# A change to a kernel

A Trainium2 kernel in raw Bass. Each change is traced through the code before it is run; then its result is given, and at the end why.

## The inputs

From the reference program:

~~~python
D_MODEL = 1024
BATCH = 1
SEQ = 256
DEPTH = 1
MIX_WIDTH = D_MODEL
PLE_DIM = 256
DA_WIDTH = MIX_WIDTH // 2
DA_HEADS = 4
DA_V_DIM = DA_WIDTH // DA_HEADS
DA_HEAD_DIM = DA_V_DIM // 2
ROT_DIM = DA_HEAD_DIM // 4
ROPE_THETA = 500000.0
Q_BLOCK = 128
HG_WIDTH = MIX_WIDTH - DA_WIDTH
HG_HEADS = 4
HG_KEY_DIM = HG_WIDTH // HG_HEADS
HG_VAL_DIM = HG_WIDTH // HG_HEADS
CHUNK = 64
D_FF = 2816
CONV_WIDTH = 3
EPS = 1e-6
IN_SPLIT_SIZES = (
    DA_HEADS * 2 * DA_HEAD_DIM,
    DA_HEADS * 2 * DA_HEAD_DIM,
    DA_HEADS * DA_V_DIM,
    HG_HEADS * HG_KEY_DIM,
    HG_HEADS * HG_KEY_DIM,
    HG_HEADS * HG_KEY_DIM,
    HG_HEADS * HG_VAL_DIM,
    HG_HEADS * HG_VAL_DIM,
)
IN_COLS = sum(IN_SPLIT_SIZES)
IN_SPLIT_POINTS = tuple(int(c) for c in np.cumsum(IN_SPLIT_SIZES)[:-1])
HEAD_DIM = 64
FOX_HEADS = 8
DSA_HEADS = 8
IDX_HEADS = 8
IDX_DIM = 32
TOPK_MAX = 256
ROPE_FRACTION = 4
N_SUBLAYERS = 3
NORM_EPS = 1e-6
FOX_WIDTH = FOX_HEADS * HEAD_DIM
def setup_inputs(seed=0):
    out = dict(first_inputs(seed))
    for name, value in second_inputs(seed + 1).items():
        if name != "x":
            out[name + "_2"] = value
    return out
def setup_inputs(seed=0):
    import zlib
    import numpy as np
    out = dict(_drawn_inputs(seed))
    spreads = {}
    factors = {'lam_q1': 8.0,
     'lam_k2': 2.871,
     'hg_lb_gamma': 3.599,
     'hg_norm_g': 2.838,
     'ffn_conv_b': 5.91,
     'norm_ple_g': 7.328,
     'ada_b_2': 3.561,
     'norm_g_2': 4.03,
     'fox_f_bias_2': 64.0,
     'fox_qk_g_2': 8.0,
     'dsa_qk_g_2': 8.0}
    for name, (base, spread) in spreads.items():
        noise = np.random.default_rng([zlib.crc32(name.encode()), seed]).standard_normal(out[name].shape)
        drawn = base * np.exp(spread * noise) if base else spread * noise
        out[name] = jnp.asarray(drawn.astype(out[name].dtype))
    for name, factor in factors.items():
        out[name] = (out[name] * factor).astype(out[name].dtype)
    return out
~~~

## The kernel

This version passes the check below. Parts that the changes do not touch are left out, as marked.

~~~python
from contextlib import ExitStack
import numpy as np
import concourse.bass as bass
from concourse import mybir
ALU = mybir.AluOpType
ACT = mybir.ActivationFunctionType
F32 = mybir.dt.float32
F32R = mybir.dt.float32r
I32 = mybir.dt.int32
AXX = mybir.AxisListType.X
P = 128
S = 256
TT = S // P
D = 1024
# ... lines 15 to 20 stand in the diff
TOPK = S // 4
LAMBDA_INIT = 0.2
THETA = 500000.0
IN1, OUT1, FFN1, PLE, PGATE = 0, 16, 20, 53, 54
FFN2, IN2, BRANCH, OUT2, FFN3, CHUNKS = 58, 91, 110, 114, 118, 151
RING = 3
# ... lines 27 to 37 left out
ROWS_B = [("ada_b", 72), ("norm_g", 24), ("c", 8), ("gamma", 16), ("foxg", 2), ("dsag", 2)]
# ... lines 39 to 45 left out
COL_B, NROW_B = offsets(ROWS_B)
# ... lines 47 to 78 left out
def two_blocks(nc, A, out):
    with ExitStack() as ctx:
# ... lines 81 to 85 left out
        def sem(name):
            if name not in sems:
                sems[name] = ctx.enter_context(nc.semaphore(name))
            return sems[name]
        raw = [sb(f"raw{r}", [2048]) for r in range(RING)]
        whi = [sb(f"whi{r}", [2048], F32R) for r in range(RING)]
        wlo = [sb(f"wlo{r}", [2048], F32R) for r in range(RING)]
        adacc = sb("adacc", [512])
        xT = sb("xT", [KT, S])
        hh = sb("hh", [KT, S], F32R)
        hl = sb("hl", [KT, S], F32R)
# ... lines 97 to 103 left out
        colsB = sb("colsB", [NROW_B])
        modT = sb("modT", [72])
# ... lines 106 to 109 left out
        ones = sb("ones", [P])
# ... lines 111 to 118 left out
        def region():
            at = [0]
            def take(*shape):
                n = int(np.prod(shape))
                v = scr[:, at[0]:at[0] + n]
                at[0] += n
                assert at[0] <= SCR, at[0]
                if len(shape) == 2:
                    return v.rearrange("p (a b) -> p a b", b=shape[1])
                if len(shape) == 3:
                    return v.rearrange("p (a b c) -> p a b c", b=shape[1], c=shape[2])
                if len(shape) == 4:
                    return v.rearrange("p (a b c d) -> p a b c d", b=shape[1], c=shape[2], d=shape[3])
                return v
# ... lines 133 to 135 left out
        psW = psX[:, 0:3, :]
        psS = psX[:, 3, :]
# ... lines 138 to 145 left out
        def colB(name, k=0, n=1):
            return colsB[:, COL_B[name] + k:COL_B[name] + k + n]
        eps, zero, one, nlam = (small[:, i:i + 1] for i in range(4))
        halfpi = small[:, 4:5]
# ... lines 150 to 153 left out
        condT = small[:, 32:40]
        ffb = small[0:8, 40:41]
        gmx, gex = small[:, 41:49], small[:, 48:64]
        take = region()
# ... lines 158 to 164 left out
        take = region()
# ... lines 166 to 172 left out
        AT = lf.rearrange("p (t h) s -> p t h s", t=TT)
# ... lines 174 to 180 left out
        hn_sq = at_qk[0].rearrange("p (h s) -> p h s", h=8)[:, 0:4]
        hn_rt = at_qk[0].rearrange("p (h s) -> p h s", h=8)[:, 4:8]
        hn_of = at_qk[1].rearrange("p (h s) -> p h s", h=8)[:, 0:4]
# ... lines 184 to 190 stand in the diff
        dkT, ikT, iqT = take(S), take(S), take(2, S)
        dvt2, iwt = take(TT, 64), take(TT, 8)
        gaS, gbS = take(KT, S), take(KT, S)
        Fc = take(S)
        m_sq, m_rt, m_xn = take(512), take(512), take(512)
        m_p = [take(384) for _ in range(2)]
        m_w = [take(384) for _ in range(2)]
# ... lines 198 to 205 left out
        def chunk_src(w, c0, cols=256):
            return w.rearrange("(k p) n -> p k n", p=P)[:, :, c0:c0 + cols]
        def kview(buf, k):
            return buf[:, :].rearrange("p (k n) -> p k n", k=k)
        sp_, pe_ = nc.sync, nc.tensor
        @block.sync
        def _(sp):
            def load(b, srcs, i=0):
                if b >= RING:
                    sp.wait_ge(sem("lo_ready"), b - 2 + 3 * i)
                for n, (dst, src) in enumerate(srcs):
                    sp.dma_start(dst, src).then_inc(sem(f"raw{b % 3}"), 16)
# ... lines 218 to 225 stand in the diff
            sp.dma_start(con[:, :], A["consts"]).then_inc(sem("con_loaded"), 16)
            n = 0
            rows = {
                "conv_w": A["ffn_conv_w"][0].rearrange("j (k p) -> (j k) p", p=P),
                "conv_b": A["ffn_conv_b"][0].rearrange("(k p) -> k p", p=P),
                "norm_mix": A["norm_mix_g"][0].rearrange("(k p) -> k p", p=P),
                "norm_ffn": A["norm_ffn_g"][0].rearrange("(k p) -> k p", p=P),
# ... lines 233 to 240 left out
            for table, at, dst in ((ROWS_A, COL_A, rowsA), (ROWS_B, COL_B, rowsB)):
                for name, cnt in table:
                    if name in rows:
                        sp.dma_start(dst[at[name]:at[name] + cnt, :], rows[name]).then_inc(small_load, 16)
            for name, key in (("foxg", "fox_qk_g_2"), ("dsag", "dsa_qk_g_2")):
                a = COL_B[name]
                for half in range(2):
                    sp.dma_start(rowsB[a:a + 2, 64 * half:64 * half + 64], A[key][0]).then_inc(small_load, 16)
            load(0, cols(0, A["w_in"][0], IN1_COLS[0][1]))
            sp.dma_start(posi[:, 0, :].bitcast(I32), A["positions"][0].partition_broadcast(P)).then_inc(sem("pos_loaded"), 16)
            for j in (1, 2):
                sp.dma_start(posi[:, j, :].bitcast(I32), A["positions_2"][0].partition_broadcast(P)).then_inc(sem("pos_loaded"), 16)
            for j, name in enumerate(("lam_q1", "lam_k1", "lam_q2", "lam_k2")):
                sp.dma_start(lamr[:, j, :], A[name][0].partition_broadcast(P)).then_inc(sem("pos_loaded"), 16)
            sp.dma_start(ffb, A["fox_f_bias_2"].rearrange("a h -> h a")).then_inc(sem("pos_loaded"), 16)
            load(1, cols(1, A["w_in"][0], IN1_COLS[1][1]))
            sp.dma_start(ptok, A["p"][0, 0].rearrange("(t p) d -> p t d", p=P)).then_inc(sem("p_loaded"), 16)
            for j in range(2, 16):
# ... lines 259 to 309 stand in the diff
                if what == "misc":
                    load(n, [(kview(raw[n % 3], KT)[:, :, at:at + w], chunk_src(wi, c, w)) for at, c, w in MISC[c0]])
                else:
                    load(n, cols(n, wi, c0))
            for j in range(4):
                w = A["w_br_fox_2" if j % 2 == 0 else "w_br_dsa_2"][0]
                load(BRANCH + j, [(kview(raw[(BRANCH + j) % 3], 4), chunk_src(w, 512 * (j // 2), 512))])
# ... lines 317 to 320 left out
            for t in range(TT):
                sp.wait_ge(sem("out_ready"), t + 1)
                sp.dma_start(o_v[:, t, :], xtok[:, t, :]).then_inc(sem("stored"), 16)
            sp.wait_ge(sem("stored"), 32)
        def raw_count(b, i=0):
            extra = sum(len(MISC[m]) - 1 for m in range(2) if b >= IN2 + 6 + m and (b - IN2 - 6 - m) % 3 == 0)
            return 16 * (b // 3 + 1 + extra) + 16 * i
        @block.scalar
        def _(act):
            a_ = nc.scalar
            def hi(b, i=0):
                if b >= CHUNKS:
                    return
                act.wait_ge(sem(f"raw{b % 3}"), raw_count(b, i))
                if b >= RING:
                    act.wait_ge(sem("wt_used"), b - 2 + 3 * i)
                a_.copy(whi[b % 3][:, :], raw[b % 3][:, :]).then_inc(sem("hi_ready"), 1)
            def norm(m, need, p, shift):
                act.wait_ge(sem("x_ready"), need)
                for half in range(2):
                    v = slice(4 * half, 4 * half + 4)
                    a_.activation(nb[:, v, :], xT[:, v, :], ACT.Square).then_inc(sem("sq_ready"), 1)
                act.wait_ge(sem("mean_ready"), m + 1)
                a_.activation(rootv[:, :], psS[:, 0:S], ACT.Sqrt, bias=eps).then_inc(sem("root_ready"), 1)
                if p is None:
                    return
                for k in range(KT):
                    act.wait_ge(sem("hs_ready"), KT * p + k + 1)
# ... lines 349 to 357 left out
            a_.copy(pTh[:, :, :], psW[:, 2, :].rearrange("p (k s) -> p k s", k=2)).then_inc(sem("p_hi"), 1)
            act.wait_ge(sem("reduced"), 1)
            a_.activation(trig[:, :, 1, :], red, ACT.Sin).then_inc(sem("act_set"), 1)
            a_.activation(kr, red, ACT.Abs).then_inc(sem("act_set"), 1)
            act.wait_ge(sem("act_set"), 2)
            a_.activation(trig[:, :, 0, :], kr, ACT.Sin, bias=halfpi, scale=-1.0).then_inc(sem("act_set"), 1)
            act.wait_ge(sem("cols_ready"), 1)
            a_.activation(condT, colB("c", 0, 8), ACT.Silu).then_inc(sem("act_set"), 1)
            act.wait_ge(sem("gam_ready"), 1)
            a_.activation(gex, gex, ACT.Exp).then_inc(sem("act_set"), 1)
            act.wait_ge(sem("lam_ready"), 2)
            a_.activation(lamt[:, 2:4], lamt[:, 0:2], ACT.Exp).then_inc(sem("act_set"), 1)
# ... lines 370 to 398 left out
            def head_norm(tag, src, step, o_ready, per_half):
                for half in range(2):
                    act.wait_ge(sem(o_ready), per_half * (half + 1))
                    a_.activation(hn_sq[:, 2 * half:2 * half + 2, :], src(half), ACT.Square).then_inc(sem(f"{tag}_sq"), 1)
# ... lines 403 to 428 left out
            def ffn(b, f, glu):
                def gate(nb_, i, first):
                    hi(nb_ + 2, i)
                    if glu:
                        act.wait_ge(sem("conv_ready"), FSTEP * f + 1 + i + first)
                    else:
                        act.wait_ge(sem("wt_used"), nb_ + 1 + 3 * i)
                    if f > 0 or first:
                        act.wait_ge(sem("actf_ready"), FSTEP * f + i + first)
                    if glu:
                        a_.activation(f_g, f_t, ACT.Gelu).then_inc(sem("ge_ready"), 1)
                    else:
                        a_.activation(f_g, psW[:, 0, :].rearrange("p (a s) -> p a s", a=2), ACT.Silu).then_inc(sem("ge_ready"), 1)
                def down(nb_, i, first):
                    hi(nb_ + 2, i)
                    act.wait_ge(sem("actf_ready"), FSTEP * f + 1 + i + first)
                    act.wait_ge(sem("wt_used"), nb_ + 1 + 3 * i)
                    a_.copy(oh[:, 0:2, :], f_a).then_inc(sem("fhi_ready"), 1)
                gate(b, 0, 0)
# ... lines 448 to 465 stand in the diff
                hi(b + 34)
            norm(1, 6, 1, lambda k: zero)
            a_.preload_act_table(ACT.Gelu)
            ffn(FFN1, 0, True)
            norm(2, 8, 2, lambda k: zero)
            hi(PLE + 2)
            for j in range(4):
                hi(PGATE + j + 2)
                act.wait_ge(sem("wt_used"), PGATE + j + 1)
                if j >= 2:
                    act.wait_ge(sem("x_ready"), 8 + j - 1)
                a_.activation(f_s[:, j % 2, :], psW[:, j % 3, :], ACT.Sigmoid).then_inc(sem("pg_sig"), 1)
# ... lines 478 to 482 left out
            def head_rms(n, width, post=None):
# ... lines 484 to 486 left out
                a_.activation(m_rt[:, 0:width], psS[:, 0:width], ACT.Sqrt, bias=eps).then_inc(sem("m_root"), 1)
            for j, (what, c0) in enumerate(IN2_COLS):
# ... lines 489 to 506 left out
                elif what == "fv":
                    a_.copy(fvt[:, :, c0 - 1024:c0 - 768], two).then_inc(sem("in2_read_act"), 1)
# ... lines 509 to 517 left out
            def softmax_heads(tag, base):
# ... lines 519 to 531 left out
                for c in range(2):
                    act.wait_ge(sem(f"{tag}_pv"), 4 * c + 4)
                    dst = slice(4 * base + 2 * c, 4 * base + 2 * c + 2)
                    a_.copy(oh[:, dst, :], psA[:, 2 + c, :].rearrange("p (a s) -> p a s", a=2)).then_inc(sem(f"{tag}_ohi"), 1)
# ... lines 536 to 545 left out
            for c in range(2):
                hi(BRANCH + 2 * c + 2)
                hi(BRANCH + 2 * c + 3)
                for t in range(2):
                    act.wait_ge(sem("mg_ready"), 2 * c + t + 1)
                    k = 4 * c + 2 * t
                    a_.copy(hh[:, k:k + 2, :], mg).then_inc(sem("mg_hi"), 1)
# ... lines 553 to 562 left out
        def _(dve):
            v_ = nc.vector
            chain = [0, 0, 0]
            def link(ins):
                chain[0] += 1
                ins.then_inc(sem("dve_link"), 1)
                dve.wait_ge(sem("dve_link"), chain[0] + chain[1] * chain[2])
            def lo(b, i=0):
                if b >= CHUNKS:
                    return
                dve.wait_ge(sem("hi_ready"), b + 1 + 3 * i)
                v_.tensor_tensor(wlo[b % 3][:, :], raw[b % 3][:, :], whi[b % 3][:, :].bitcast(F32),
                                 ALU.subtract).then_inc(sem("lo_ready"), 1)
            def norm(m, p, gain, shift):
                dve.wait_ge(sem("root_ready"), m + 1)
                link(v_.reciprocal(rstd[:, :], rootv[:, :]))
                def low(k):
                    dve.wait_ge(sem("hhi_ready"), KT * p + k + 1)
                    v_.scalar_tensor_tensor(hl[:, k, :], nb[:, k, :], shift(k), hh[:, k, :].bitcast(F32),
                                            ALU.add, ALU.subtract).then_inc(sem("hlo_ready"), 1)
                for k in range(KT):
                    dst, s = (nb, "hs_ready") if p is not None else (xT, "x_ready")
                    v_.scalar_tensor_tensor(dst[:, k, :], xT[:, k, :], gain(k), rstd[:, :],
                                            ALU.mult, ALU.mult).then_inc(sem(s), 1)
                    if p is not None and k:
                        low(k - 1)
                if p is not None:
                    low(KT - 1)
            v_.memset(ones1k[:, :], 1.0 / D)
            v_.memset(ones128[:, :], 1.0 / P)
# ... lines 593 to 600 stand in the diff
            v_.tensor_copy(colsB[:, :], psS[:, P:P + NROW_B]).then_inc(sem("cols_ready"), 1)
            dve.wait_ge(sem("x_tr"), 1)
            v_.tensor_copy(xT[:, 0:4, :], accv[:, 0:4, :]).then_inc(sem("x_ready"), 1)
            dve.wait_ge(sem("x_copy"), 1)
            dve.wait_ge(sem("cols_ready"), 1)
            v_.tensor_scalar(subg, colA("subln"), 1.0 - LAMBDA_INIT, None, ALU.mult).then_inc(sem("x_ready"), 1)
# ... lines 607 to 630 left out
            c1 = 6.28125
# ... lines 632 to 637 left out
            for j in range(2):
                v_.tensor_tensor_reduce(lamp[:, j, :], lamr[:, 2 * j, :], lamr[:, 2 * j + 1, :], 1.0, 0.0,
                                        ALU.mult, ALU.add, lamt[:, j:j + 1]).then_inc(sem("lam_ready"), 1)
            dve.wait_ge(sem("act_set"), 5)
# ... lines 642 to 645 left out
            v_.tensor_scalar(omlb, lb, -1.0, 1.0, ALU.mult, ALU.add).then_inc(sem("lb_ready"), 1)
            dve.wait_ge(sem("act_set"), 6)
# ... lines 648 to 677 left out
            def diffs(n):
# ... lines 679 to 689 left out
                B = LEVELS[n - 1]
                H = B // 2
                q, k = (qk[n % 2][:, i, :].rearrange("p (r b s) -> p r b s", r=8, s=B) for i in range(2))
                def rows(x, off):
                    return x.rearrange("p h t s -> p (h t) s")[:, :, off:off + P].rearrange("p r (b s) -> p r b s", s=B)
                f0, f1, b0 = rows(Ef, 0), rows(Ef, 1), rows(Eb, 0)
                nb_ = P // B
# ... lines 697 to 703 left out
            def scaled(n):
# ... lines 705 to 711 left out
                B = LEVELS[n - 1]
# ... lines 713 to 720 left out
            def place(n):
                dve.wait_ge(sem("lev_mm"), n + 1)
                for t in range(TT):
                    src = psA[:, 2 * (n % 2) + t, :].rearrange("p (h s) -> p h s", h=4)
                    if n == 0:
                        dst = AT[:, t, :, P * (1 - t):P * (1 - t) + P]
                    else:
                        dst = AT[:, t, :, P * t:P * t + P]
# ... lines 729 to 798 left out
            for j in range(4):
# ... lines 800 to 802 left out
                v_.tensor_tensor(x, x, psW[:, j % 3, :].rearrange("p (a s) -> p a s", a=2), ALU.add).then_inc(sem("x_ready"), 1)
            gatep = psW[:, 0, :].rearrange("p (a s) -> p a s", a=2)
            upp = psW[:, 1, :].rearrange("p (a s) -> p a s", a=2)
            def conv(f, nb_, i, first):
                dve.wait_ge(sem("wt_used"), nb_ + 1 + 3 * i)
                if first:
                    dve.wait_ge(sem("ge_ready"), FSTEP * f + i + first)
                for t in range(2):
                    def tap(j):
                        if isinstance(i, int):
                            return colsA[:, 22 * j + 2 * (i + first) + t:22 * j + 2 * (i + first) + t + 1]
                        return colsA[:, bass.ds(2 * i + (22 * j + 2 * first + t), 1)]
                    ft = f_t[:, t, :]
                    link(v_.tensor_scalar(ft, gatep[:, t, :], tap(1), tap(3), ALU.mult, ALU.add))
# ... lines 817 to 846 stand in the diff
                if f > 0 or first:
                    dve.wait_ge(sem("flo_ready"), FSTEP * f + i + first)
                v_.tensor_tensor(f_a, f_g, upp, ALU.mult).then_inc(sem("actf_ready"), 1)
            def hidden_lo(f, i, first):
# ... lines 851 to 896 stand in the diff
                        x = xT[:, 4 * c:4 * c + 4, :]
                        v_.tensor_tensor(x, x, accv[:, 4 * c:4 * c + 4, :], ALU.add).then_inc(sem("x_ready"), 1)
                else:
                    for k in range(KT):
# ... lines 901 to 907 stand in the diff
                lo(PGATE + j + 2)
                dve.wait_ge(sem("pg_sig"), j + 1)
                dve.wait_ge(sem("wt_used"), PLE + 1)
                v = slice(2 * j, 2 * j + 2)
# ... lines 912 to 927 stand in the diff
            def normed(n):
                what = IN2_COLS[n][0]
# ... lines 930 to 932 left out
                gain = {"fq": foxg_q, "fk": colB("foxg", 1), "dq": dsag_q, "misc": colB("dsag", 1)}[what]
                dst = {"fq": fqT, "fk": fkT, "dq": dqT}.get(what)
                dst = dkT if dst is None else dst[:, 2 * (n % 2):2 * (n % 2) + 2, :].rearrange("p a s -> p (a s)")
                v_.scalar_tensor_tensor(dst, psW[:, n % 3, 0:w], gain, m_rt[:, 0:w], ALU.mult, ALU.mult).then_inc(sem("in2_read_dve"), 1)
            for j, (what, c0) in enumerate(IN2_COLS):
# ... lines 938 to 940 left out
                if (what, c0) == ("misc", 1):
                    dve.wait_ge(sem("wt_used"), IN2 + j + 1)
                    v_.tensor_scalar(lgs[0][0:8, :], psA[0:8, 0, 0:S], ffb, None, ALU.add).then_inc(sem("ff_x"), 1)
# ... lines 944 to 976 left out
            def out_lo(tag, base):
                for c in range(2):
                    dve.wait_ge(sem(f"{tag}_ohi"), c + 1)
                    dst = slice(4 * base + 2 * c, 4 * base + 2 * c + 2)
# ... lines 981 to 1010 left out
            for c in range(2):
# ... lines 1012 to 1014 left out
                for t in range(2):
# ... lines 1016 to 1020 left out
                    if c or t:
                        dve.wait_ge(sem("mg_hi"), 2 * c + t)
                        dve.wait_ge(sem("mg_lo"), 2 * c + t)
                    v_.tensor_tensor(mg, ga, gb, ALU.add).then_inc(sem("mg_ready"), 1)
                    dve.wait_ge(sem("mg_hi"), 2 * c + t + 1)
                    dve.wait_ge(sem("mg_ready"), 2 * c + t + 1)
                    v_.tensor_tensor(hl[:, k:k + 2, :], mg, hh[:, k:k + 2, :].bitcast(F32),
                                     ALU.subtract).then_inc(sem("mg_lo"), 1)
            for j in range(4):
                lo(OUT2 + j + 2)
                dve.wait_ge(sem("wt_used"), OUT2 + j + 1)
                for t in range(2):
                    k = 2 * j + t
# ... lines 1034 to 1040 stand in the diff
                pe.wait_ge(sem("lo_ready"), b + 1 + 3 * i)
            def mm3(dst, ws, w, xh, xl, start, stop):
                wh, wl = (w(kview(b, ws[1])) for b in (whi[ws[0] % 3], wlo[ws[0] % 3]))
                pe.matmul(dst, wh, xh, start=start, stop=False, skip_group_check=True)
                pe.matmul(dst, wh, xl, start=False, stop=False, skip_group_check=True)
                return pe.matmul(dst, wl, xh, start=False, stop=stop, skip_group_check=True)
# ... lines 1047 to 1051 left out
            def gemm(b, bank, xh, xl, i=0, first=None, done="wt_used"):
                have(b, i)
                for t in range(2):
                    for k in range(KT):
                        if first is not None and t == 0:
                            pe.wait_ge(sem("hlo_ready"), KT * first + k + 1)
                        ins = mm3(bank[:, 256 * t:256 * t + 256], (b, KT), lambda w: w[:, k, P * t:P * t + P],
                                  xh[:, k, :], xl[:, k, :], k == 0, k == KT - 1)
                ins.then_inc(sem(done), 1)
# ... lines 1061 to 1079 left out
            pe.transpose(psS[:, 0:NROW_A], rowsA[0:NROW_A, :], ident[0:NROW_A, 0:NROW_A]).then_inc(sem("ada_sum"), 1)
            pe.transpose(psS[:, P:P + NROW_B], rowsB[0:NROW_B, :], ident[0:NROW_B, 0:NROW_B]).then_inc(sem("cols_tr"), 1)
# ... lines 1082 to 1132 left out
            for n in range(4):
# ... lines 1134 to 1136 left out
                pe.matmul(psW[:, n % 3, :], rotA, x, start=True, stop=True).then_inc(sem("rot1"), 1)
# ... lines 1138 to 1170 left out
            for j in range(4):
                if j == 3:
                    pe.wait_ge(sem("x_ready"), 3)
                gemm(OUT1 + j, psW[:, j % 3, :], oh, ol)
            def down(b, i, f, first):
                have(b, i)
                pe.wait_ge(sem("flo_ready"), FSTEP * f + i + first)
                for o in range(KT):
# ... lines 1179 to 1193 stand in the diff
                for a in range(4):
# ... lines 1195 to 1223 stand in the diff
                for k in range(2):
                    ins = mm3(accv[:, o, :], (PLE, 2), lambda w: w[:, k, P * o:P * o + P], pTh[:, k, :], pTl[:, k, :],
                              o % 2 == 0 and k == 0, k == 1)
            ins.then_inc(sem("wt_used"), 1)
            mean(2)
            for j in range(4):
# ... lines 1230 to 1237 stand in the diff
                pe.wait_ge(sem("m_sq"), n + 1)
                if n:
                    pe.wait_ge(sem("m_root"), n)
                pe.matmul(psS[:, 0:w], mean64, m_sq[:, 0:w], start=True, stop=True).then_inc(sem("m_mean"), 1)
            for j, (what, c0) in enumerate(IN2_COLS):
# ... lines 1243 to 1281 left out
            def softmax_heads(tag, score, v_of, prev):
# ... lines 1283 to 1289 left out
                for h in range(8):
# ... lines 1291 to 1302 left out
                    rows = slice(64 * (h % 2), 64 * (h % 2) + 64)
                    t = h // 2
                    dst = psA[rows, 2 + t // 2, 256 * (t % 2):256 * (t % 2) + 256]
# ... lines 1306 to 1308 left out
            def fox_score(h, bank):
                r = slice(64 * (h % 2), 64 * (h % 2) + 64)
                for qt in range(2):
                    w = P * (qt + 1)
                    dst = bank[:, P * qt:P * qt + w]
# ... lines 1314 to 1344 left out
            for j in range(4):
                b, c, br = BRANCH + j, j // 2, j % 2
                have(b)
                if c:
                    pe.wait_ge(sem("mg_lo"), 2)
# ... lines 1350 to 1354 left out
                ins.then_inc(sem("wt_used"), 1)
            pe.wait_ge(sem("mg_lo"), 4)
            for j in range(4):
# ... lines 1358 to 1364 stand in the diff
                    ins = pe.transpose(psA[:, 2 * t + k // 4, P * (k % 4):P * (k % 4) + P],
                                       xT[:, k, P * t:P * t + P], ident)
                ins.then_inc(sem("out_tr"), 1)
_NAMES = ["x", "p", "positions", "norm_mix_g", "w_in", "lam_q1", "lam_k1", "lam_q2", "lam_k2", "da_subln_g",
          "hg_lb_gamma", "hg_norm_g", "w_out", "norm_ffn_g", "w_ffn_gate", "w_ffn_up", "ffn_conv_w", "ffn_conv_b",
          "w_ffn_down", "norm_ple_g", "w_ple", "w_ple_gate", "final_norm_g", "c_2", "positions_2", "ada_w_2",
# ... lines 1371 to 1387 left out
~~~

## The check

Each version is built for the chip and then run in the instruction-level simulator with its race detector on. The run must end, and the outputs must be finite and agree with the reference within bounds. A version can fail by a data race, a semaphore race, a deadlock, NaN or inf, wrong values, a read of memory that it has not written, or a refusal by the build. The simulator fills memory that was never written with NaN and refuses most reads of bytes that still belong to an earlier tile.

## Change 1, to the kernel above

~~~diff
--- before.py
+++ after.py
@@ -15,6 +15,8 @@
 KT = D // P
 FF = 2816
 FSTEP = FF // 256
+ADA_UNITS = 14
+ADA_GROUPS = (9 * D - 256 * ADA_UNITS) // 512
 EPS = 1e-6
 BIG = -1e30
 PICKED = -3e38
@@ -184,7 +186,7 @@
         take = region()
         f_t, f_g, f_a = take(2, S), take(2, S), take(2, S)
         f_s = take(2, 512)
-        adar = [take(4, 512) for _ in range(2)]
+        adar = [take(2048) for _ in range(2)]
         take = region()
         fqT, fkT, dqT = take(4, S), take(4, S), take(4, S)
         fvt = take(TT, 512)
@@ -218,8 +220,11 @@
             def cols(b, w, c0):
                 return [(kview(raw[b % 3], KT), chunk_src(w, c0))]
             def rows2(b, w, r0):
-                return [(kview(raw[b % 3], 2), w[bass.ds(r0, 256), :].rearrange("(k p) n -> p k n", p=P))]
+                rows = slice(r0, r0 + 256) if isinstance(r0, int) else bass.ds(r0, 256)
+                return [(kview(raw[b % 3], 2), w[rows, :].rearrange("(k p) n -> p k n", p=P))]
             def coldyn(b, w, c0):
+                if isinstance(c0, int):
+                    return cols(b, w, c0)
                 return [(kview(raw[b % 3], KT), w.rearrange("(k p) n -> p k n", p=P)[:, :, bass.ds(c0, 256)])]
             small_load = sem("small_loaded")
             sp.dma_start(xtok, A["x"][0].rearrange("(t p) d -> p t d", p=P)).then_inc(sem("x_loaded"), 16)
@@ -259,51 +264,65 @@
                 load(j, cols(j, A["w_in"][0], IN1_COLS[j][1]))
             for j in range(4):
                 load(OUT1 + j, cols(OUT1 + j, A["w_out"][0], 256 * j))
-            def ada(g, r, first=False):
-                if not first:
-                    sp.wait_ge(sem("ada_used"), 2 * g + r)
-                sp.dma_start(adar[r][:, :, :], A["ada_w_2"][0].rearrange("(k p) n -> p k n", p=P)[
-                    :, 4 * r:4 * r + 4, bass.ds(512 * g, 512)]).then_inc(sem(f"ada{r}_loaded"), 16)
-            def ffn(b, w1, w3, w2, ada0):
-                if ada0 == 0:
-                    sp.wait_ge(sem("x_ready"), 3)
-                    ada(0, 0, True)
+            adaw = A["ada_w_2"][0].rearrange("(k p) n -> p k n", p=P)
+            def ada_unit(u):
+                if not (isinstance(u, int) and u == 0):
+                    sp.wait_ge(sem("ada0_used"), u)
+                c0 = 256 * u if isinstance(u, int) else bass.ds(256 * u, 256)
+                src = adaw[:, :, 256 * u:256 * u + 256] if isinstance(u, int) else adaw[:, :, c0]
+                sp.dma_start(kview(adar[0], KT), src).then_inc(sem("ada0_loaded"), 16)
+            def ada_group(g, r):
+                if r == 0:
+                    sp.wait_ge(sem("ada0_used"), ADA_UNITS + g)
+                elif not (isinstance(g, int) and g == 0):
+                    sp.wait_ge(sem("ada1_used"), g)
+                c0 = 256 * ADA_UNITS + 512 * g
+                src = adaw[:, 4 * r:4 * r + 4, c0:c0 + 512] if isinstance(g, int) else adaw[:, 4 * r:4 * r + 4, bass.ds(c0, 512)]
+                sp.dma_start(kview(adar[r], 4), src).then_inc(sem(f"ada{r}_loaded"), 16)
+            def ffn(b, w1, w3, w2, ada):
                 load(b, cols(b, w1, 0))
                 load(b + 1, cols(b + 1, w3, 0))
-                with sp.Fori(0, 9) as i:
-                    load(b + 2, coldyn(b + 2, w1, 256 * i + 256), i)
-                    if ada0 is not None:
-                        ada(ada0 + i, 1)
-                    load(b + 3, coldyn(b + 3, w3, 256 * i + 256), i)
-                    load(b + 4, rows2(b + 4, w2, 256 * i), i)
-                    if ada0 is not None:
-                        ada(ada0 + 1 + i, 0)
-                last = FSTEP - 1
-                load(b + 29, cols(b + 29, w1, 256 * last))
-                load(b + 30, cols(b + 30, w3, 256 * last))
-                load(b + 31, [(kview(raw[(b + 31) % 3], 2), w2[256 * last - 256:256 * last, :].rearrange("(k p) n -> p k n", p=P))])
-                load(b + 32, [(kview(raw[(b + 32) % 3], 2), w2[256 * last:256 * last + 256, :].rearrange("(k p) n -> p k n", p=P))])
-            ffn(FFN1, A["w_ffn_gate"][0], A["w_ffn_up"][0], A["w_ffn_down"][0], 0)
+                if ada:
+                    ada(0, 0)
+                def step(i):
+                    for n, chunk in enumerate((coldyn(b + 2, w1, 256 * i + 256), coldyn(b + 3, w3, 256 * i + 256),
+                                               rows2(b + 4, w2, 256 * i))):
+                        load(b + 2 + n, chunk, i)
+                        if ada:
+                            ada(i, n + 1)
+                if ada:
+                    step(0)
+                    step(1)
+                with sp.Fori(2 if ada else 0, FSTEP - 2) as i:
+                    step(i)
+                step(FSTEP - 2)
+                load(b + 32, rows2(b + 32, w2, 256 * (FSTEP - 1)))
+            sp.wait_ge(sem("x_ready"), 3)
+            def units(i, n):
+                if n == 2 and not (isinstance(i, int) and i < 2):
+                    ada_unit(i - 1)
+            def groups(i, n):
+                if isinstance(i, int) and i == 0:
+                    if n < 3:
+                        ada_unit(11 + n)
+                    else:
+                        ada_group(0, 0)
+                elif n == 2 and not (isinstance(i, int) and i == 1):
+                    ada_group(i - 1, 0)
+                    ada_group(i - 1, 1)
+            ada_unit(0)
+            ffn(FFN1, A["w_ffn_gate"][0], A["w_ffn_up"][0], A["w_ffn_down"][0], units)
             load(PLE, [(kview(raw[PLE % 3], 2), A["w_ple"][0].rearrange("(k p) n -> p k n", p=P))])
+            ada_unit(9)
             for j in range(4):
                 load(PGATE + j, cols(PGATE + j, A["w_ple_gate"][0], 256 * j))
-            w1, w3, w2 = (A[f"ffn1_{w}_2"][0] for w in ("w1", "w3", "w2"))
-            b = FFN2
-            load(b, cols(b, w1, 0))
-            load(b + 1, cols(b + 1, w3, 0))
-            with sp.Fori(0, 8) as i:
-                load(b + 2, coldyn(b + 2, w1, 256 * i + 256), i)
-                ada(9 + i, 1)
-                load(b + 3, coldyn(b + 3, w3, 256 * i + 256), i)
-                load(b + 4, rows2(b + 4, w2, 256 * i), i)
-                ada(10 + i, 0)
-            for i in (8, 9):
-                load(b + 2 + 3 * i, cols(b + 2 + 3 * i, w1, 256 * (i + 1)))
-                if i == 8:
-                    ada(17, 1)
-                load(b + 3 + 3 * i, cols(b + 3 + 3 * i, w3, 256 * (i + 1)))
-                load(b + 4 + 3 * i, [(kview(raw[(b + 4 + 3 * i) % 3], 2), w2[256 * i:256 * i + 256, :].rearrange("(k p) n -> p k n", p=P))])
-            load(b + 32, [(kview(raw[(b + 32) % 3], 2), w2[2560:2816, :].rearrange("(k p) n -> p k n", p=P))])
+                if j == 2:
+                    ada_unit(10)
+            ada_group(0, 1)
+            ffn(FFN2, *(A[f"ffn1_{w}_2"][0] for w in ("w1", "w3", "w2")), groups)
+            for g in (9, 10):
+                ada_group(g, 0)
+                ada_group(g, 1)
             wi = A["w_in_2"][0]
             for j, (what, c0) in enumerate(IN2_COLS):
                 n = IN2 + j
@@ -448,18 +467,10 @@
                 hi(b + 3)
                 act.wait_ge(sem("actf_ready"), FSTEP * f + 1)
                 a_.copy(oh[:, 0:2, :], f_a).then_inc(sem("fhi_ready"), 1)
-                loops = [(9, 0)] if f != 1 else [(8, 0), (1, 8)]
-                for cnt, i0 in loops:
-                    bb = b + 2 + 3 * i0
-                    if cnt > 1:
-                        with act.Fori(0, cnt) as i:
-                            gate(bb, i, i0 + 1)
-                            hi(bb + 3, i)
-                            down(bb + 2, i, i0 + 1)
-                    else:
-                        gate(bb, 0, i0 + 1)
-                        hi(bb + 3)
-                        down(bb + 2, 0, i0 + 1)
+                with act.Fori(0, FSTEP - 2) as i:
+                    gate(b + 2, i, 1)
+                    hi(b + 5, i)
+                    down(b + 4, i, 1)
                 gate(b + 29, 0, 10)
                 hi(b + 32)
                 down(b + 31, 0, 10)
@@ -593,8 +604,8 @@
             v_.memset(ones[:, :], 1.0)
             v_.memset(zero, 0.0)
             v_.memset(zeros[:, :], 0.0)
-            v_.memset(one, 1.0).then_inc(sem("ada_used"), 1)
-            v_.memset(halfpi, float(np.pi / 2)).then_inc(sem("mod_ready"), 1)
+            v_.memset(one, 1.0)
+            v_.memset(halfpi, float(np.pi / 2))
             v_.memset(eps, EPS).then_inc(sem("small_set"), 1)
             dve.wait_ge(sem("cols_tr"), 1)
             v_.tensor_copy(colsA[:, :], psS[:, 0:NROW_A])
@@ -817,30 +828,41 @@
                     link(v_.scalar_tensor_tensor(ft[:, 1:S], gatep[:, t, 0:S - 1], tap(0), ft[:, 1:S], ALU.mult, ALU.add))
                     ins = v_.scalar_tensor_tensor(ft[:, 0:S - 1], gatep[:, t, 1:S], tap(2), ft[:, 0:S - 1], ALU.mult, ALU.add)
                 ins.then_inc(sem("conv_ready"), 1)
+            def ada_unit(u):
+                dve.wait_ge(sem("ada0_loaded"), 16 * u + 16)
+                if isinstance(u, int) and u == 0:
+                    dve.wait_ge(sem("act_set"), 4)
+                dve.wait_ge(sem("ada_sum"), u + 1)
+                w = kview(adar[0], KT)
+                for k in range(KT):
+                    if k == 0:
+                        ins = v_.tensor_scalar(adacc[:, 0:256], w[:, k, :], condT[:, k:k + 1], None, ALU.mult)
+                    else:
+                        ins = v_.scalar_tensor_tensor(adacc[:, 0:256], w[:, k, :], condT[:, k:k + 1], adacc[:, 0:256],
+                                                      ALU.mult, ALU.add)
+                    if k < KT - 1:
+                        link(ins)
+                ins.then_inc(sem("ada0_used"), 1)
             def ada_part(g, r):
-                if isinstance(g, int) and g == 0:
-                    dve.wait_ge(sem("act_set"), 4)
-                dve.wait_ge(sem(f"ada{r}_loaded"), 16 * g + 16)
-                if r == 0 and not (isinstance(g, int) and g == 0):
-                    dve.wait_ge(sem("ada_sum"), g + 1)
+                if r == 0:
+                    dve.wait_ge(sem("ada0_loaded"), 16 * (g + ADA_UNITS) + 16)
+                    dve.wait_ge(sem("ada_sum"), g + ADA_UNITS + 1)
+                else:
+                    dve.wait_ge(sem("ada1_loaded"), 16 * g + 16)
+                    dve.wait_ge(sem("ada0_used"), g + ADA_UNITS + 1)
+                w = kview(adar[r], 4)
                 for k in range(4):
-                    kk = 4 * r + k
-                    if kk == 0:
-                        ins = v_.tensor_scalar(adacc[:, :], adar[r][:, k, :], condT[:, kk:kk + 1], None, ALU.mult)
+                    c = condT[:, 4 * r + k:4 * r + k + 1]
+                    if r == 0 and k == 0:
+                        ins = v_.tensor_scalar(adacc[:, :], w[:, k, :], c, None, ALU.mult)
                     else:
-                        ins = v_.scalar_tensor_tensor(adacc[:, :], adar[r][:, k, :], condT[:, kk:kk + 1], adacc[:, :],
-                                                      ALU.mult, ALU.add)
+                        ins = v_.scalar_tensor_tensor(adacc[:, :], w[:, k, :], c, adacc[:, :], ALU.mult, ALU.add)
                     if k < 3:
                         link(ins)
-                ins.then_inc(sem("ada_used"), 1)
-                dve.wait_ge(sem("ada_used"), 2 * g + r + 2)
-            def ada_out(g):
-                dve.wait_ge(sem("ada_sum"), g + 2)
-                if isinstance(g, int):
-                    dst, b = modT[:, 4 * g:4 * g + 4], colB("ada_b", 4 * g, 4)
-                else:
-                    dst, b = modT[:, bass.ds(4 * g, 4)], colsB[:, bass.ds(4 * g + COL_B["ada_b"], 4)]
-                v_.tensor_tensor(dst, psS[:, 256:260], b, ALU.add).then_inc(sem("mod_ready"), 1)
+                ins.then_inc(sem(f"ada{r}_used"), 1)
+            def modulation(pieces, c0, c1):
+                dve.wait_ge(sem("ada_sum"), pieces + 1)
+                link(v_.tensor_tensor(modT[:, c0:c1], psS[:, 256 + c0:256 + c1], colB("ada_b", c0, c1 - c0), ALU.add))
             def hidden(f, nb_, i, first):
                 dve.wait_ge(sem("wt_used"), nb_ + 1 + 3 * i)
                 dve.wait_ge(sem("ge_ready"), FSTEP * f + 1 + i + first)
@@ -851,46 +873,40 @@
                 dve.wait_ge(sem("fhi_ready"), FSTEP * f + 1 + i + first)
                 dve.wait_ge(sem("actf_ready"), FSTEP * f + 1 + i + first)
                 v_.tensor_tensor(ol[:, 0:2, :], f_a, oh[:, 0:2, :].bitcast(F32), ALU.subtract).then_inc(sem("flo_ready"), 1)
-            def step(f, nb_, i, first, ada):
-                lo(nb_ + 2, i)
+            def step(f, b, i):
+                lo(b + 4, i)
                 if f == 0:
-                    conv(f, nb_, i, first)
-                if ada is not None:
-                    ada_part(ada + i, 0)
-                lo(nb_ + 3, i)
-                hidden(f, nb_ + 1, i, first)
-                if ada is not None:
-                    ada_part(ada + i, 1)
-                lo(nb_ + 4, i)
-                hidden_lo(f, i, first)
-                if ada is not None:
-                    ada_out(ada + i)
-            def ffn(b, f, ada, gate):
+                    conv(f, b + 2, i, 1)
+                if f == 1:
+                    ada_part(i, 0)
+                lo(b + 5, i)
+                hidden(f, b + 3, i, 1)
+                if f == 0:
+                    ada_unit(i)
+                if f == 1:
+                    ada_part(i, 1)
+                lo(b + 6, i)
+                hidden_lo(f, i, 1)
+            def ffn(b, f, gate):
                 lo(b + 2)
                 if f == 0:
                     conv(f, b, 0, 0)
                 lo(b + 3)
                 hidden(f, b + 1, 0, 0)
                 hidden_lo(f, 0, 0)
-                before = chain[0]
-                chain[1] = (4 if f == 0 else 0) + (6 if ada is not None else 0)
-                loops = [(9, 0)] if f != 1 else [(8, 0), (1, 8)]
-                for cnt, i0 in loops:
-                    bb = b + 2 + 3 * i0
-                    g = None if ada is None else ada + i0
-                    start = chain[0]
-                    if cnt > 1:
-                        with dve.Fori(0, cnt) as i:
-                            chain[2] = i
-                            step(f, bb, i, i0 + 1, g)
-                        assert chain[0] - start == chain[1], (chain[0] - start, chain[1])
-                        chain[0] = start + chain[1] * cnt
-                        chain[2] = 0
-                    else:
-                        step(f, bb, 0, i0 + 1, g)
-                step(f, b + 29, 0, 10, None)
+                links, start = [11, 6, 0][f], chain[0]
+                chain[1] = links
+                with dve.Fori(0, FSTEP - 2) as i:
+                    chain[2] = i
+                    step(f, b, i)
+                assert chain[0] - start == links, (chain[0] - start, links)
+                chain[0], chain[1], chain[2] = start + links * (FSTEP - 2), 0, 0
+                step(f, b, FSTEP - 2)
+                if f == 1:
+                    ada_part(10, 0)
+                    ada_part(10, 1)
+                    modulation(ADA_UNITS + ADA_GROUPS, 2 * ADA_UNITS, 72)
                 lo(b + 34)
-                chain[1] = 0
                 dve.wait_ge(sem("wt_used"), b + 33)
                 if gate is None:
                     for c in range(2):
@@ -901,7 +917,7 @@
                         v_.scalar_tensor_tensor(xT[:, k, :], accv[:, k, :], gate(k), xT[:, k, :], ALU.mult,
                                                 ALU.add).then_inc(sem("x_ready"), 1)
             norm(1, 1, lambda k: colA("norm_ffn", k), lambda k: zero)
-            ffn(FFN1, 0, 0, None)
+            ffn(FFN1, 0, None)
             norm(2, 2, lambda k: colA("norm_ple", k), lambda k: zero)
             lo(PLE + 2)
             for j in range(4):
@@ -912,16 +928,18 @@
                 sg = f_s[:, j % 2, :].rearrange("p (a s) -> p a s", a=2)
                 link(v_.tensor_tensor(sg, sg, accv[:, v, :], ALU.mult))
                 v_.tensor_tensor(xT[:, v, :], xT[:, v, :], sg, ALU.add).then_inc(sem("x_ready"), 1)
+                ada_unit(10 + j)
+            dve.wait_ge(sem("root_ready"), 4)
+            modulation(ADA_UNITS, 0, 2 * ADA_UNITS)
             norm(3, None, lambda k: colA("final", k), None)
             def gains(s):
-                dve.wait_ge(sem("mod_ready"), 19 if s else 10)
                 v_.scalar_tensor_tensor(gain2[:, 8 * s:8 * s + 8], modT[:, 24 * s + 8:24 * s + 16], 1.0,
                                         colB("norm_g", 8 * s, 8), ALU.add, ALU.mult)
                 gate = modT[:, 24 * s + 16:24 * s + 24]
                 link(v_.tensor_scalar(gate, gate, 1.0 if s == 1 else 0.5, None, ALU.mult))
             gains(0)
             norm(4, 3, lambda k: gain2[:, k:k + 1], lambda k: modT[:, k:k + 1])
-            ffn(FFN2, 1, 9, lambda k: modT[:, 16 + k:17 + k])
+            ffn(FFN2, 1, lambda k: modT[:, 16 + k:17 + k])
             gains(1)
             gains(2)
             norm(5, 4, lambda k: gain2[:, 8 + k:9 + k], lambda k: modT[:, 24 + k:25 + k])
@@ -1034,7 +1052,7 @@
                     v_.scalar_tensor_tensor(xT[:, k, :], psW[:, j % 3, 256 * t:256 * t + 256], modT[:, 40 + k:41 + k],
                                             xT[:, k, :], ALU.mult, ALU.add).then_inc(sem("x_ready"), 1)
             norm(6, 5, lambda k: gain2[:, 16 + k:17 + k], lambda k: modT[:, 48 + k:49 + k])
-            ffn(FFN3, 2, None, lambda k: modT[:, 64 + k:65 + k])
+            ffn(FFN3, 2, lambda k: modT[:, 64 + k:65 + k])
         @block.tensor
         def _(pe):
             def have(b, i=0):
@@ -1179,15 +1197,15 @@
                     for k in range(2):
                         ins = mm3(accv[:, o, :], (b, 2), lambda w: w[:, k, P * o:P * o + P], oh[:, k, :], ol[:, k, :], False, False)
                 ins.then_inc(sem("wt_used"), 1)
-            def ada_sums(g):
-                pe.wait_ge(sem("ada_used"), 2 * g + 3)
-                if not (isinstance(g, int) and g == 0):
-                    pe.wait_ge(sem("mod_ready"), g + 1)
-                for k in range(4):
-                    ins = pe.matmul(psS[:, 256 + k:257 + k], adacc[:, P * k:P * k + P], ones[:, 0:1], start=True, stop=True,
+            def ada_sums(sem_used, u, n):
+                pe.wait_ge(sem(sem_used), (u if sem_used == "ada0_used" else u - ADA_UNITS) + 1)
+                c0 = 256 + (2 * u if n == 2 else 4 * u - 2 * ADA_UNITS)
+                for k in range(n):
+                    dst = psS[:, c0 + k:c0 + k + 1] if isinstance(u, int) else psS[:, bass.ds(c0 + k, 1)]
+                    ins = pe.matmul(dst, adacc[:, P * k:P * k + P], ones[:, 0:1], start=True, stop=True,
                                     skip_group_check=True)
                 ins.then_inc(sem("ada_sum"), 1)
-            def ffn(b, f, norm_m, p, ada, acc_free):
+            def ffn(b, f, norm_m, p, acc_free):
                 mean(norm_m)
                 pe.wait_ge(sem(acc_free[0]), acc_free[1])
                 pe.wait_ge(sem("small_set"), 1)
@@ -1195,29 +1213,23 @@
                     pe.matmul(psA[:, a, :], zeros[:, :], zeros[:, 0:1].broadcast_to([P, 512]), start=True, stop=False, skip_group_check=True)
                 gemm(b, psW[:, 0, :], hh, hl, first=p)
                 gemm(b + 1, psW[:, 1, :], hh, hl)
-                def step(bb, i, first, g):
+                def step(i):
+                    pe.wait_ge(sem("ge_ready" if f else "conv_ready"), FSTEP * f + i + 1)
+                    gemm(b + 2, psW[:, 0, :], hh, hl, i)
+                    pe.wait_ge(sem("actf_ready"), FSTEP * f + i + 1)
+                    gemm(b + 3, psW[:, 1, :], hh, hl, i)
+                    down(b + 4, i, f, 1)
                     if f == 0:
-                        pe.wait_ge(sem("conv_ready"), FSTEP * f + i + first)
-                    else:
-                        pe.wait_ge(sem("ge_ready"), FSTEP * f + i + first)
-                    gemm(bb, psW[:, 0, :], hh, hl, i)
-                    pe.wait_ge(sem("actf_ready"), FSTEP * f + i + first)
-                    gemm(bb + 1, psW[:, 1, :], hh, hl, i)
-                    down(bb + 2, i, f, first)
-                    if g is not None:
-                        ada_sums(g + i)
-                loops = [(9, 0)] if f != 1 else [(8, 0), (1, 8)]
-                for cnt, i0 in loops:
-                    bb = b + 2 + 3 * i0
-                    g = None if ada is None else ada + i0
-                    if cnt > 1:
-                        with pe.Fori(0, cnt) as i:
-                            step(bb, i, i0 + 1, g)
-                    else:
-                        step(bb, 0, i0 + 1, g)
-                step(b + 29, 0, 10, None)
+                        ada_sums("ada0_used", i, 2)
+                    if f == 1:
+                        ada_sums("ada1_used", i + ADA_UNITS, 4)
+                with pe.Fori(0, FSTEP - 2) as i:
+                    step(i)
+                step(FSTEP - 2)
                 down(b + 32, 0, f, 11)
-            ffn(FFN1, 0, 1, 1, 0, ("da_of", 2))
+                if f == 1:
+                    ada_sums("ada1_used", 10 + ADA_UNITS, 4)
+            ffn(FFN1, 0, 1, 1, ("da_of", 2))
             pe.wait_ge(sem("x_ready"), 8)
             have(PLE)
             for o in range(KT):
@@ -1230,8 +1242,11 @@
                 if j == 3:
                     pe.wait_ge(sem("pg_sig"), 1)
                 gemm(PGATE + j, psW[:, j % 3, :], hh, hl, first=2 if j == 0 else None)
+                if j:
+                    ada_sums("ada0_used", 9 + j, 2)
+            ada_sums("ada0_used", 13, 2)
             mean(3)
-            ffn(FFN2, 1, 4, 3, 9, ("x_ready", 12))
+            ffn(FFN2, 1, 4, 3, ("x_ready", 12))
             mean(5)
             def head_mean(n):
                 w = 256 if IN2_COLS[n][0] == "misc" else 512
@@ -1358,7 +1373,7 @@
                 if j == 3:
                     pe.wait_ge(sem("x_ready"), 30)
                 gemm(OUT2 + j, psW[:, j % 3, :], hh, hl)
-            ffn(FFN3, 2, 6, 5, None, ("mg_lo", 4))
+            ffn(FFN3, 2, 6, 5, ("mg_lo", 4))
             pe.wait_ge(sem("x_ready"), 44)
             for t in range(TT):
                 for k in range(KT):
~~~

### Trace

1. Hunks in order.
 - Constants: `ADA_UNITS` = 14, `ADA_GROUPS` = (9216 − 3584)/512 = 11.
 - `adar` becomes two flat 2048-float tiles.
 - Sync queue: `rows2` and `coldyn` accept ints; `ada_unit`, `ada_group`, `units` and `groups` replace `ada`; one `ffn` serves both blocks, with `Fori(2, 9)` where `ada` is given.
 - ACT: one loop of 9 for every f.
 - DVE: the increments on the `one` and `halfpi` memsets go; new `ada_unit`, `ada_part`, `modulation`, `step`; units 10..13 run in the PLE loop; the `mod_ready` waits go.
 - PE: `ada_sums` writes psS columns 256..327, at a register offset inside loops; new `step`; sums are added between the PGATE gemms.

2. Column coverage. Units 0..13 cover weight columns 0..3583, and unit u lands at psS 256+2u, 256+2u+1. Groups use u = 14..24: c0 = 256+4·14−28 = 284 up to 324, ending at 327. `modulation` reads 256..283 and then 284..327, giving modT 0..27 and 28..71. There is no gap or overlap, and 328 ≤ 512 stays inside the bank.

3. Does anything overwrite those columns, now that they live for a whole FFN? The printed psS users up to the end of FFN2, the sums and `modulation` apart, are `psS[:, 0:S]` for the norm, `psS[:, 0:NROW_A]`, and `psS[:, P:P + NROW_B]` with NROW_B = 72+24+8+16+2+2 = 124, ending at 252. `head_mean` writes 512 columns, but after FFN2. The body of `mean` is left out, and its result is read as 0:S. Each sum is a single `start=True` matmul, which per the Trainium skill's PSUM page clears bits over the bank and not data. Earlier columns therefore keep their values, and no sum accumulates.

4. `ada_sum` counts. The rowsA transpose gives 1. Unit u waits for u+1, and PE raises it to u+2; after 14 units it is 15. `ada_part(g, 0)` waits for g+15, and group g raises it to g+16. The second `modulation` waits for 14+11+1 = 26 = 1+14+11. `ada0_used` reaches u+1 per unit, then 15+g after part (g,0), which is the value `ada_part(g, 1)` waits for. `ada1_used` is g+1, matching `(u - ADA_UNITS) + 1`. `adacc` is rewritten only after the PE sum that read it.

5. FFN1 loads on sync. `ada(i, n + 1)` gives n = 1..3. Unit 0 precedes the FFN; nothing is issued at i = 0 or 1; i = 2 issues unit 1; i = 8 issues unit 7; i = 9 issues unit 8; unit 9 follows PLE. DVE uses unit i in step i. Unit 1 is issued after chunk b+9, whose load needs lo(b+6), done at the end of DVE step 0. In general unit i needs lo(b+3+3i), from step i−1, and `ada0_used` ≥ i. For unit 9, PLE = b+33 needs lo(b+30), from step 8, and `ada0_used` ≥ 9. No cycle.

6. PLE phase. Unit 10 is issued after load 56 (needs lo(53), done) with used ≥ 10. Unit 11 comes after loads 58 and 59; lo(56) runs at DVE j=0, and used ≥ 11 also comes from j=0. Unit 12 follows load 60 (lo(57), j=1). Load 61 needs lo(58), at the head of j=2; unit 13 needs used ≥ 13, from the end of j=2; and it precedes load 62, which needs lo(59) in j=3. PE sums units 10, 11, 12 after gemms j = 1, 2, 3, then 13. Could PE waiting on unit 10 starve the sigmoids? DVE j=0 needs only `pg_sig` 1, from gemm 0. Unit 12 needs unit 11's sum, which PE issues after gemm 56. ACT j=2 needs gemm 56 and `x_ready` 9, both reached earlier. No cycle here either.

7. FFN2. `ada_group(0, 1)` has no wait: `adar[1]` has no earlier user, and the region was released by `sp.wait_ge(sem("x_ready"), 3)`, which precedes it on the same queue. `ada_group(0, 0)` waits for used ≥ 14. Step 2 issues group 1 after chunk b+9; step 9 issues group 8; groups 9 and 10 follow. Group (10,0) waits for 24 = 14+10, after part (9,0); group (10,1) waits for `ada1_used` 10. The IN2 load comes behind it. DVE step 9 runs `ada_part(i, 1)` before `lo(b + 6, i)` = lo(91), so the IN2 chunk is requested before DVE blocks on it. `ada_part(10, 0)` waits for `ada_sum` 25, and PE's i = 9 sum gives it. This closes without a hang.

8. Load semaphores. Unit u waits for 16u+16 on `ada0_loaded`; group g waits for 16(g+14)+16. Each load waits until the previous tile was consumed, so one DMA is in flight per semaphore and 16 is a full completion.

9. `dve_link`. `conv` has 2 links × 2 = 4 and `ada_unit` has 7, so 11. Two `ada_part` calls have 3+3 = 6. For f = 2 the list says 0, and no printed link sits in that path. The base `start + links*9` is right for the peeled step, where `chain[2]` is 0.

10. Bank conflicts on psS. The first `modulation` follows `root_ready` 4, so PE's `mean(3)` and ACT's Sqrt on that bank are over. PE's next psS write, `mean(4)`, depends on squares of the xT that DVE's `norm(3, ...)` writes later. The second one waits for the last sum, and `mean(5)` depends on `x_ready` increments that DVE issues afterwards. In PLE, sums start after gemm PGATE+1, behind gemm PGATE's `hlo_ready` wait, so norm 2's Sqrt has finished. No pair stays unordered.

11. Removed increments. `one` and `halfpi` now rely on `small_set`, raised by the later `eps` memset, as `zeros` does for PE. The DVE queue is strict FIFO, and the DRAIN lets the next op start only once the pipe is empty. Some waits around `halfpi` are left out. The `act_set` 4 wait is not emitted when u is a loop value, but `dve.wait_ge(sem("act_set"), 5)` stands earlier on DVE and covers condT. The gains read modT only after the link inside `modulation`.

12. Peeled steps. i = 9, first = 1 gives `wt_used` b+30, tap index 20+t, rows 2304..2559, then rows 2560..2815 for b+32. ACT's `gate(b + 2, i, 1)`, `hi(b + 5, i)`, `down(b + 4, i, 1)` over nine trips meet its printed tail at b+29.

13. Operands. `kview(adar[0], KT)` is [P, 8, 256], matching the source; `kview(adar[r], 4)` is [P, 4, 512]. The register-offset matmul output moves only along the free dimension in one bank, at 4-byte elements. The Trainium skill does not say anything against it. `i - 1` on a loop value is new, and whether the builder takes it cannot be settled from these lines.

14. Weighing. No fault was found on any schedule. The riskiest access is the long-lived psS 256..327 read by `modulation` beside the mean traffic; `dve.wait_ge(sem("root_ready"), 4)` closes the first read and `ada_sum` 26 the second. What doubt remains concerns register-offset PSUM outputs and omitted lines. The forecast is a pass.

Verdict before the run: it passes the check (chance of passing: 84 in 100).

### Result

The version deadlocked.

~~~text
DeadlockException: Deadlock detected!
simulate(): machine quiescent with 43 timeline(s) still parked — deadlock:
  core 0 I-1289: parked on SemWait { wait: SyncWait { sync_type: semaphore, id: 187, ant_name: Some("out_tr"), wait_mode: sem_ge_imm, wait_value: Some(1), wait_reg: None }, receive_overhead_ns: 8 }
  core 0 I-2881: parked on SemWait { wait: SyncWait { sync_type: semaphore, id: 119, ant_name: Some("hi_ready"), wait_mode: sem_ge_imm, wait_value: Some(152), wait_reg: None }, receive_overhead_ns: 7 }
  core 0 I-396: parked on SemWait { wait: SyncWait { sync_type: semaphore, id: 114, ant_name: Some("out_ready"), wait_mode: sem_ge_imm, wait_value: Some(1), wait_reg: None }, receive_overhead_ns: 0 }
  core 0 I-7632: parked on SemWait { wait: SyncWait { sync_type: semaphore, id: 202, ant_name: Some("flo_ready"), wait_mode: sem_ge_imm, wait_value: Some(33), wait_reg: None }, receive_overhead_ns: 29 }
[cut]
~~~

## Trying a fix

In the message, which is cut, I-2881 waits for `hi_ready` 152 and I-7632 for `flo_ready` 33. The change's `step(f, b, FSTEP - 2)` runs the peeled DVE step with i = 9. In FFN3, b is 118, so `lo(b + 6, i)` is called as lo(124, 9). The guard `if b >= CHUNKS` sees 124, below 151, and the wait asks for 124 + 1 + 27 = 152. Only chunks 0 to 150 exist, so ACT stops at 151. Formerly the call was lo(151), which returned. DVE never reaches `hidden_lo(2, 9, 1)`, whose increment makes `flo_ready` 33; PE's `down(b + 32, 0, f, 11)` and the output follow it. The guard must count 3·i when i is an int. Placing that in `lo` keeps `step` uniform. FFN1 and FFN2 reach existing chunks 53 and 91; the printed peeled ACT calls use i = 0.

~~~diff
--- before.py
+++ after.py
@@ -580,5 +580,5 @@
                 dve.wait_ge(sem("dve_link"), chain[0] + chain[1] * chain[2])
             def lo(b, i=0):
-                if b >= CHUNKS:
+                if b + (3 * i if isinstance(i, int) else 0) >= CHUNKS:
                     return
                 dve.wait_ge(sem("hi_ready"), b + 1 + 3 * i)
~~~

With i = 9 the guard now computes 151 and returns, so DVE goes on to `hidden_lo` and raises `flo_ready` to 33. PE then finishes the last down product and the final norm and stores can follow. Loop values of i keep the old test; their highest chunk is 148. No count or space changes. What remains is a fault behind the hang, such as wrong modulation values that only the final comparison would show. Chance of passing: 91 in 100.

The patched version passed the check.

The run confirms that the hang is gone and the outputs agree; the patched version was not run on a chip. The patch cures the fault: `lo` again skips a chunk that does not exist. It gives up no overlap and no part of the change. Passing the offset in `b` with i = 0 would not have been enough by itself: the new `step` fixes `first` at 1 and takes the taps, the counts and the index of the ada work from i, so these would have to be passed as well. The forecast's "the final norm" after FFN3 is wrong: the printed `colA("final", k)` norm is `norm(3, ...)`, before FFN2, and PE's transposes follow FFN3.

## Why change 1 failed

The rule comes from the code: a call names chunk `b + 3 * i`, so a guard that ends the sequence must return exactly when that sum is past the last chunk. Before the change the peeled step carried its offset in `b` with i = 0, so the guard on `b` alone saw the whole chunk number. A chip would hang too (not run), since nothing raises the semaphore to the awaited count.

The trace in hindsight. Step 12 missed the fault. The values that it lists hold, but they are not all that the peeled step uses. It checked the peeled i = 9 for `wt_used`, taps and rows, but never evaluated `lo(b + 6, i)` for `FFN3`, although step 7 had evaluated that very call as lo(91) for `FFN2`. It was assumed that moving the peeled step's offset from `b` into `i` left every helper unchanged. The printed `if b >= CHUNKS`, and ACT's `down(b + 31, 0, 10)` beside DVE's new form, showed the mismatch.

Step 14's "No fault was found on any schedule" reports a search that missed this call, and its doubt lay elsewhere, on register-offset outputs and omitted lines.

Step 11 also said that the DRAIN lets the next op start only once the pipe is empty. The Trainium skill's VectorE page says that a next op that is not held starts earlier, and that the DRAIN does not make a same-engine read-after-write safe, so that sentence was too strong. The conclusion of step 11, that the removed increments do no harm, is not contradicted by the check: the patched version passes without them.

The counts in steps 4 to 9 hold on recount, and step 13's doubt about `i - 1` is settled for the builder, as the program was built and simulated.

To carry over. When a peeled iteration is changed from folded offsets with i = 0 to a base plus an integer i, evaluate every helper's early-return guard with the effective index, for the last caller in the chunk sequence as well as the first.
